# Modulated transformer block with two FFNs, attention and gated convolution

A Trainium2 kernel in Tile, and a series of changes to it. Each change is traced through the code, then its result is given.

`run` walks one list of weight and modulation entries and keeps up to five raw weight tiles loading on the sync queue. Each weight half is split into a high part by ScalarE and a remainder by VectorE, and `consume` then issues its matmuls and calls `tick`, which starts the work that `at` deferred by a number of ticks. The FFN forms gate and up products in token-major PSUM tiles, multiplies them, transposes them through TensorE in `flip_split` and feeds the result to the down projection. The pools have fixed slot counts per tag. The code runs under `tc.manual_schedule()`, and Tile's slots and dependencies order the engines.

## The inputs

The reference program's inputs, by name, type and shape:

~~~text
x: float32 [1, 256, 2048]
c: float32 [1, 2048]
w_ada: float32 [1, 2048, 18432]
b_ada: float32 [1, 18432]
w1_gu: float32 [1, 2048, 11264]
w1_down: float32 [1, 5632, 2048]
w_in: float32 [1, 2048, 6144]
q_norm_w: float32 [1, 128]
k_norm_w: float32 [1, 128]
conv_w: float32 [1, 3, 1024]
w_out: float32 [1, 2048, 2048]
w2_gu: float32 [1, 2048, 11264]
w2_down: float32 [1, 5632, 2048]
~~~

## The kernel

This version passes the check below.

~~~python
import math
from collections import deque
from contextlib import ExitStack
import concourse.bass as bass
import concourse.tile as tile
from concourse import mybir
from concourse._compat import with_exitstack
from concourse.masks import make_identity
F32 = mybir.dt.float32
F32R = mybir.dt.float32r
AF = mybir.ActivationFunctionType
ALU = mybir.AluOpType
AX = mybir.AxisListType
P = 128
T = 256
D = 2048
KD = D // P
FF = 5632
H = 8
HD = 128
AW = 1024
EPS = 1e-6
NEG = -1.0e30
NRAW = 5
AHEAD = 4
NT2 = 6
W0, W1, W2, W3, W4 = 1.0, 0.5, 1.0, 1.0, 0.0
CUT = -1
GO = 6
ATT0 = 4
QP = 4
ST = 2
DB, DQ, DS, DL, DT = 1, 1, 0, 0, 0
OUT = 3
LAG = 0
CB = 2
CW = CB * P
PE_KS = (3, 7, 11)
KEEP = 2
LAST = (0, 1, 4, 5, 2, 3, 6, 7, 10, 8, 9)
SET_A = (0, 1, 2, 3, 10)
SET_B = (4, 5, 6, 7, 8, 9)
GROUPS = ((0, 6), (6, 11))
class Kern:
    def __init__(self, ctx, tc, x, c, w_ada, b_ada, w1_gu, w1_down, w_in, q_norm_w, k_norm_w,
                 conv_w, w_out, w2_gu, w2_down, out):
        self.tc, self.nc = tc, tc.nc
        self.x, self.c, self.out = x[0], c, out[0]
        self.w_ada, self.b_ada = w_ada[0], b_ada
        self.w1_gu, self.w1_down, self.w2_gu, self.w2_down = w1_gu[0], w1_down[0], w2_gu[0], w2_down[0]
        self.w_in, self.w_out = w_in[0], w_out[0]
        self.qn_w, self.kn_w, self.conv_w = q_norm_w, k_norm_w, conv_w[0]
        pool = lambda name, bufs, **kw: ctx.enter_context(tc.tile_pool(name=name, bufs=bufs, **kw))
        self.const = pool("const", 1)
        self.big = pool("big", 6)
        self.rawp = pool("rawp", NRAW)
        self.hip = pool("hip", AHEAD + 1)
        self.lop = pool("lop", AHEAD + 1)
        self.adap = pool("adap", 1)
        self.ev = pool("ev", 2)
        self.t2 = pool("t2", NT2)
        self.small = pool("small", 2)
        self.psA = pool("psA", 6, space=bass.MemoryType.PSUM)
        self.psM = pool("psM", 2, space=bass.MemoryType.PSUM)
        self.n = 0
        self.later = deque()
        self.soft = deque()
        self.have = set()
    def nm(self, s):
        self.n += 1
        return f"{s}_{self.n}"
    def tmp(self):
        return self.t2.tile([P, 520], F32, tag="t2", name=self.nm("t2"))
    def misc(self):
        return self.psM.tile([P, 512], F32, tag="m", name=self.nm("m"))
    def acc(self):
        return [self.psA.tile([P, 512], F32, tag="acc", name=self.nm("acc")) for _ in range(2)]
    def bigt(self, dt=F32R):
        return self.big.tile([P, 4, 2, T], dt, tag="big", name=self.nm("big"))
    def tiny(self, w=8, tag="tiny"):
        return self.small.tile([P, w], F32, tag=f"{tag}{w}", name=self.nm(tag))
    def constants(self):
        nc = self.nc
        self.ident = self.const.tile([P, P], F32, name="ident")
        make_identity(nc, self.ident)
        self.ones = self.const.tile([P, P], F32, name="ones")
        nc.vector.memset(self.ones, 1.0)
        self.epsb = self.const.tile([P, 1], F32, name="epsb")
        nc.vector.memset(self.epsb, EPS)
        self.later_keys = self.const.tile([P, P], F32, name="later_keys")
        nc.gpsimd.memset(self.later_keys, 1.0)
        nc.gpsimd.affine_select(out=self.later_keys, in_=self.later_keys, compare_op=ALU.is_gt, fill=0.0,
                                base=0, pattern=[[-1, P]], channel_multiplier=1)
        self.causal = self.const.tile([P, 384], F32, name="causal")
        nc.gpsimd.memset(self.causal, 0.0)
        for o in (0, 256):
            nc.gpsimd.affine_select(out=self.causal[:, o:o + P], in_=self.causal[:, o:o + P], compare_op=ALU.is_gt,
                                    fill=NEG, base=0, pattern=[[1, P]], channel_multiplier=-1)
        self.quad = self.const.tile([P, P], F32, name="quad")
        nc.vector.tensor_add(self.quad[:, 0:32], self.ident[:, 0:32], self.ident[:, 32:64])
        for q in (2, 3):
            nc.vector.tensor_add(self.quad[:, 0:32], self.quad[:, 0:32], self.ident[:, 32 * q:32 * q + 32])
        for q in (1, 2, 3):
            nc.vector.tensor_copy(self.quad[:, 32 * q:32 * q + 32], self.quad[:, 0:32])
    def vectors(self):
        nc = self.nc
        crow = self.tmp()
        nc.scalar.dma_start(crow[0:16, 0:P], self.c.rearrange("o (j p) -> (o j) p", p=P))
        self.load_x()
        nc.scalar.preload_act_table(AF.Silu)
        ps = self.misc()
        nc.tensor.transpose(ps[:, 0:16], crow[0:16, 0:P], self.ident[0:16, 0:16])
        self.cact = self.const.tile([P, 16], F32, name="cact")
        nc.scalar.activation(self.cact, ps[:, 0:16], AF.Silu)
        rows = self.tmp()
        b = self.b_ada.rearrange("o (j p) -> (o j) p", p=P)
        self.row_loads = [(rows[:, 0:P], b[0:P]), (rows[0:16, P:2 * P], b[P:144]),
                          (rows[16:40, P:2 * P], self.conv_w.rearrange("k (j p) -> (k j) p", p=P)),
                          (rows[40:41, P:2 * P], self.qn_w), (rows[41:42, P:2 * P], self.kn_w)]
        self.rows = rows
        vec = self.const.tile([P, 170], F32, name="vec")
        self.b_lo, self.b_hi = vec[:, 42:170], vec[:, 0:16]
        self.convw = vec[:, 16:40].rearrange("p (k j) -> p k j", j=8)
        self.qw, self.kw = vec[:, 40:41], vec[:, 41:42]
        self.kws = self.const.tile([P, 1], F32, name="kws")
        self.vec = vec
        self.mod = self.const.tile([P, 144], F32, name="mod")
    def more_vectors(self):
        nc, rows, vec = self.nc, self.rows, self.vec
        ps = self.misc()
        nc.tensor.transpose(ps[:, 0:42], rows[0:42, P:2 * P], self.ident[0:42, 0:42])
        nc.tensor.transpose(ps[:, P:2 * P], rows[:, 0:P], self.ident)
        nc.scalar.copy(vec[:, 42:170], ps[:, P:2 * P])
        nc.scalar.copy(vec[:, 0:42], ps[:, 0:42])
        nc.scalar.mul(self.kws, self.kw, 1.0 / math.sqrt(HD))
    def ada_step(self, acc, w, k):
        nc = self.nc
        if k == 0:
            nc.vector.tensor_scalar_mul(acc, w, self.cact[:, 0:1])
        else:
            nc.vector.scalar_tensor_tensor(acc, w, self.cact[:, k:k + 1], acc, op0=ALU.mult, op1=ALU.add)
    def ada_half(self, sec, half):
        st = {}
        nc = self.nc
        def alloc():
            return self.adap.tile([P, 1024], F32, tag="ada", name=self.nm("ada"))
        def done(acc):
            st["val"] = self.small.tile([P, 32], F32, tag="val", name=self.nm("val"))
            def fold(q):
                tr = self.tmp()
                nc.vector.transpose(tr[:, 0:512], acc[:, 512 * q:512 * (q + 1)])
                nc.vector.reduce_sum(st["val"][:, 16 * q:16 * (q + 1)],
                                     tr[:, 0:512].rearrange("p (b e) -> p b e", e=32), axis=AX.X)
                if q == 1:
                    self.at(QP, pe)
                    self.at(QP + 1, finish)
            return [lambda: fold(0), lambda: fold(1)]
        def pe():
            st["ps"] = self.misc()
            nc.tensor.matmul(st["ps"][:, 0:32], self.quad, st["val"], start=True, stop=True)
        def finish():
            ps = st["ps"][:, 0:32].rearrange("p (j q) -> p q j", q=4)
            cs = slice(16 * sec + 8 * half, 16 * sec + 8 * half + 8)
            o, b = self.mod[:, cs], (self.b_lo[:, cs] if sec < 8 else self.b_hi[:, 8 * half:8 * half + 8])
            for q in range(4):
                r = slice(32 * q, 32 * q + 32)
                nc.vector.tensor_add(o[r], ps[r, q, :], b[r])
            self.ada_post(o, ("", "scale", "" if sec == 5 else "half")[sec % 3])
            self.have.add((sec, half))
        def make(r):
            def fn(raw):
                raw = raw.rearrange("p a b -> p (a b)").rearrange("p (a b) -> p a b", a=2)
                if r == 0:
                    st["acc"] = alloc()
                for a in range(2):
                    self.soft.append(lambda a=a: self.ada_step(st["acc"], raw[:, a, :], 2 * r + a))
                if r == 7:
                    self.soft.extend(done(st["acc"]))
            return fn
        c0 = sec * D + 1024 * half
        def parts(r):
            return lambda raw: [(raw.rearrange("p a b -> p (a b)").rearrange("p (a b) -> p a b", a=2),
                                 self.w_ada[256 * r:256 * (r + 1), c0:c0 + 1024].rearrange("(k p) c -> p k c", p=P))]
        return [dict(kind="ada", fn=make(r), parts=parts(r)) for r in range(8)]
    def ada_chunk(self, ch):
        nc = self.nc
        st = {}
        direct = PE_KS if ch == 0 else ()
        def on_pe(w, one, first, last):
            for j in range(4):
                nc.tensor.matmul(st["ps"][:, j:j + 1], w[:, j * P:(j + 1) * P], one, start=first and j == 0,
                                 stop=last and j == 3, skip_group_check=True)
        def make(r):
            def fn(raw):
                if r == 0:
                    if ch == 0:
                        self.ada_acc = self.adap.tile([P, 2, 512], F32, tag="ada", name=self.nm("ada"))
                    st["acc"] = self.ada_acc[:, ch % 2, :]
                for a in range(4):
                    k = 4 * r + a
                    if k not in direct:
                        self.soft.append(lambda a=a, k=k: self.ada_step(st["acc"], raw[:, a, :], k))
                for k in range(4 * r, 4 * r + 4):
                    if k in direct:
                        if k == direct[0]:
                            st["ps"] = self.misc()
                        on_pe(raw[:, k % 4, :], self.cact[:, k:k + 1], k == direct[0], False)
            return fn
        def parts(r):
            return lambda raw: [(raw[:, :, CW * s:CW * (s + 1)],
                                 self.w_ada[512 * r:512 * (r + 1), D * s + CW * ch:D * s + CW * (ch + 1)].rearrange("(k p) c -> p k c", p=P))
                                for s in range(2)] + (self.row_loads if ch == 0 and r == 0 else [])
        ents = [dict(kind="ada", fn=make(r), now=True, parts=parts(r)) for r in range(4)]
        def end():
            while self.soft:
                self.soft.popleft()()
            if not direct:
                st["ps"] = self.misc()
            on_pe(st["acc"], self.ones[:, 0:1], not direct, True)
            a, b = CB * ch, CB * ch + CB
            nc.vector.scalar_tensor_tensor(self.mod[:, 16 + a:16 + b], st["ps"][:, CB:2 * CB], 1.0, self.b_lo[:, 16 + a:16 + b],
                                           op0=ALU.add, op1=ALU.add)
            nc.vector.tensor_add(self.mod[:, a:b], st["ps"][:, 0:CB], self.b_lo[:, a:b])
            self.shifted(a, self.scaled(a))
        return ents, end
    def want(self, sec, half):
        while (sec, half) not in self.have and (self.soft or self.later):
            self.ease(len(self.soft))
            self.flush()
        assert (sec, half) in self.have, (sec, half)
    def ada_post(self, o, post):
        nc = self.nc
        if post == "scale":
            nc.vector.tensor_scalar_add(o, o, 1.0)
        elif post == "half":
            nc.vector.tensor_scalar_mul(o, o, 0.5)
    def weights(self, w, r0, c0, cons):
        return dict(kind="w", ap=w[r0:r0 + 512, c0:c0 + 512].rearrange("(k p) c -> p k c", p=P), cons=cons)
    def at(self, delay, fn):
        self.later.append([delay, fn])
    def flush(self):
        while self.later:
            first = min(e[0] for e in self.later)
            due = [e for e in self.later if e[0] == first]
            self.later = deque(e for e in self.later if e[0] > first)
            for e in due:
                e[1]()
    def ease(self, n):
        for _ in range(min(len(self.soft), max(1, n))):
            self.soft.popleft()()
    def tick(self):
        due = [e for e in self.later if e[0] <= 0]
        self.later = deque(e for e in self.later if e[0] > 0)
        for e in self.later:
            e[0] -= 1
        for e in due:
            e[1]()
    def run(self, entries):
        nc = self.nc
        pend = deque()
        raws = deque()
        loads = [e for e in entries if e["kind"] != "call"]
        issued = done = 0
        def issue():
            nonlocal issued
            while issued < min(len(loads), done + NRAW):
                raw = self.rawp.tile([P, 4, 512], F32, tag="raw", name=self.nm("raw"))
                e = loads[issued]
                for part, ap in e["parts"](raw) if "parts" in e else [(raw, e["ap"])]:
                    nc.sync.dma_start(part, ap)
                raws.append(raw)
                issued += 1
        def consume():
            cons, h, hi, lo = pend.popleft()
            cons(h, hi, lo)
            self.tick()
        issue()
        for e in entries:
            if e["kind"] == "call":
                while len(pend) > e.get("keep", len(pend)):
                    consume()
                e["fn"]()
                continue
            issue()
            raw = raws.popleft()
            done += 1
            if e["kind"] == "ada":
                e["fn"](raw)
                if e.get("now"):
                    while len(self.soft) > LAG:
                        self.soft.popleft()()
                continue
            def high(h, raw=raw):
                hi = self.hip.tile([P, 2, 512], F32R, tag="hi", name=self.nm("hi"))
                nc.scalar.copy(hi, raw[:, 2 * h:2 * h + 2, :])
                return hi
            def prepare(h, e=e, raw=raw, hi=None):
                hi = hi or high(h)
                lo = self.lop.tile([P, 2, 512], F32R, tag="lo", name=self.nm("lo"))
                nc.vector.tensor_sub(lo, raw[:, 2 * h:2 * h + 2, :], hi.bitcast(F32))
                pend.append((e["cons"], h, hi, lo))
            if "between" in e:
                his = [high(h) for h in range(2)]
                e["between"]()
                for h in range(2):
                    prepare(h, hi=his[h])
                continue
            if e.get("fresh"):
                self.high, self.prepare = high, prepare
                while pend and pend[0][0] is not e["cons"]:
                    consume()
                self.norm_rest()
                continue
            for h in range(2):
                prepare(h)
                self.ease(len(self.soft) - 8)
                if len(pend) > AHEAD:
                    consume()
                self.ease(1)
        while pend:
            consume()
        self.flush()
    def mm_T(self, accs, hi, lo, rhs, first, last, pairs=(0, 1)):
        nc = self.nc
        for pr in pairs:
            for i in range(2):
                for kk in range(2):
                    cs = slice((2 * pr + i) * P, (2 * pr + i + 1) * P)
                    o = accs[pr][i]
                    nc.tensor.matmul(o, hi[:, kk, cs], rhs[kk].rearrange("p a t -> p (a t)"),
                                     start=first and kk == 0, stop=False)
                    nc.tensor.matmul(o[:, 0:T], lo[:, kk, cs], rhs[kk][:, 0, :],
                                     start=False, stop=last and kk == 1)
    def mm_D(self, acc, hi, lo, rhs, first, last, i):
        nc = self.nc
        cs = slice((2 + i) * P, (3 + i) * P)
        o = acc[i][:, 0:T]
        for kk in range(2):
            nc.tensor.matmul(o, hi[:, kk, cs], rhs[kk][:, 0, :], start=first and kk == 0, stop=False)
            nc.tensor.matmul(o, hi[:, kk, cs], rhs[kk][:, 1, :], start=False, stop=False)
            nc.tensor.matmul(o, lo[:, kk, cs], rhs[kk][:, 0, :], start=False, stop=last and kk == 1)
    def group_T(self, w, rows, c0, rhs_of, finish, finish_one=None):
        state = {}
        out = []
        nu = len(rows)
        def make(u):
            def cons(h, hi, lo):
                first, last = u == 0 and h == 0, u == nu - 1 and h == 1
                rhs = [rhs_of(4 * u + 2 * h + kk) for kk in range(2)]
                if first:
                    state["accs"] = [self.acc(), self.acc()]
                accs = state["accs"]
                if u < nu - 1 and finish_one:
                    self.mm_T(accs, hi, lo, rhs, first, False, (0,))
                    for i in range(2):
                        self.mm_D(accs[1], hi, lo, rhs, first, False, i)
                elif u < nu - 1:
                    self.mm_T(accs, hi, lo, rhs, first, False)
                elif h == 0:
                    self.mm_T(accs, hi, lo, rhs, first, False, (0,))
                    state["held"] = (accs, hi, lo, rhs, first, False, (1,))
                else:
                    self.mm_T(accs, hi, lo, rhs, False, True, (0,))
                    finish(0, accs[0])
                    if finish_one:
                        for i in range(2):
                            self.mm_D(accs[1], *state["held"][1:-1], i)
                            self.mm_D(accs[1], hi, lo, rhs, False, True, i)
                        for i in range(2):
                            finish_one(i, accs[1][i][:, 0:T])
                    else:
                        self.mm_T(*state["held"])
                        self.mm_T(accs, hi, lo, rhs, False, True, (1,))
                        finish(1, accs[1])
            return cons
        for u in range(nu):
            out.append(self.weights(w, rows[u], c0, make(u)))
        return out
    def evacuate(self, acc):
        c = self.ev.tile([P, 2, 512], F32, tag="ev", name=self.nm("ev"))
        for i in range(2):
            self.nc.scalar.copy(c[:, i, :], acc[i])
        return c
    def half_sum(self, acc, out):
        c = self.evacuate(acc)
        self.nc.vector.tensor_add(out, c[:, :, 0:T], c[:, :, T:2 * T])
    def split(self, dst, src):
        nc = self.nc
        nc.scalar.copy(dst[:, :, 0, :], src)
        nc.vector.tensor_sub(dst[:, :, 1, :], src, dst[:, :, 0, :].bitcast(F32))
    def mm_N(self, acc, hi, lo, h, first, last):
        nc = self.nc
        for tt in range(2):
            ts = slice(tt * P, (tt + 1) * P)
            for kk in range(2):
                nc.tensor.matmul(acc[tt], h[kk][:, 0, ts], hi[:, kk, :], start=first and kk == 0, stop=False, skip_group_check=True)
                nc.tensor.matmul(acc[tt], h[kk][:, 0, ts], lo[:, kk, :], start=False, stop=False, skip_group_check=True)
                nc.tensor.matmul(acc[tt], h[kk][:, 1, ts], hi[:, kk, :], start=False, stop=last and kk == 1,
                                 skip_group_check=True)
    def flip_split(self, dst, src):
        nc = self.nc
        for pr in range(2):
            ps = self.misc()
            for i in range(2):
                for tt in range(2):
                    nc.tensor.transpose(ps[:, i * T + tt * P:i * T + (tt + 1) * P],
                                        src[tt][:, (2 * pr + i) * P:(2 * pr + i + 1) * P], self.ident)
            self.split(dst[:, 2 * pr:2 * pr + 2], ps.rearrange("p (i t) -> p i t", i=2))
    def rsqrt(self, y, v, x, scale, t):
        nc = self.nc
        nc.scalar.activation(y, x, AF.Ln, bias=self.epsb, scale=scale)
        nc.scalar.activation(y, y, AF.Exp, scale=-0.5)
        def rest():
            nc.vector.tensor_scalar(v, x, scale, EPS, op0=ALU.mult, op1=ALU.add)
            nc.vector.tensor_mul(t, y, y)
            nc.vector.scalar_tensor_tensor(t, t, -0.5, v, op0=ALU.mult, op1=ALU.mult)
            nc.vector.scalar_tensor_tensor(y, t, 1.5, y, op0=ALU.add, op1=ALU.mult)
        return rest
    def table(self):
        self.nc.scalar.preload_act_table_set("natural_log_exp_and_others")
    def norm_end(self, sec):
        self.rrow = self.ssq
        self.hS = self.const.tile([P, KD, 2, T], F32R, tag="hS", name=self.nm("hS"))
        self.h_done, self.h_sec = 0, sec
        nc = self.nc
        s, y = self.tmp(), self.rrow
        v, t = s[:, 0:T], s[:, T:2 * T]
        nc.scalar.activation(y, self.ss[:, 0:T], AF.Ln, bias=self.epsb, scale=1.0 / D)
        nc.scalar.activation(y, y, AF.Exp, scale=-0.5)
        nc.scalar.activation(t, y, AF.Square)
        def norm_rest():
            for u in (sec, sec + 1):
                self.want(u, 0)
            nc.vector.tensor_scalar(v, self.ss[:, 0:T], 1.0 / D, EPS, op0=ALU.mult, op1=ALU.add)
            xn = self.tmp()[:, 0:512].rearrange("p (i t) -> p i t", i=2)
            sc = self.mod[:, 16 * (sec + 1):16 * (sec + 1) + 2]
            nc.vector.scalar_tensor_tensor(xn[:, 0, :], self.xT[:, 0, :], sc[:, 0:1], y, op0=ALU.mult, op1=ALU.mult)
            nc.vector.scalar_tensor_tensor(t, t, -0.5, v, op0=ALU.mult, op1=ALU.mult)
            nc.vector.scalar_tensor_tensor(xn[:, 0, :], t, 1.5, xn[:, 0, :], op0=ALU.add, op1=ALU.mult)
            nc.vector.scalar_tensor_tensor(y, t, 1.5, y, op0=ALU.add, op1=ALU.mult)
            nc.vector.scalar_tensor_tensor(xn[:, 1, :], self.xT[:, 1, :], sc[:, 1:2], y, op0=ALU.mult, op1=ALU.mult)
            self.shifted(0, xn)
            self.h_done = 2
            self.prepare(1)
            self.need_h(4)
        self.norm_rest = norm_rest
    def scaled(self, k):
        nc = self.nc
        xn = self.tmp()[:, 0:512].rearrange("p (i t) -> p i t", i=2)
        for i in range(2):
            sc = self.mod[:, 16 * (self.h_sec + 1) + k + i:16 * (self.h_sec + 1) + k + i + 1]
            nc.vector.scalar_tensor_tensor(xn[:, i, :], self.xT[:, k + i, :], sc, self.rrow, op0=ALU.mult, op1=ALU.mult)
        return xn
    def shifted(self, k, xn):
        nc = self.nc
        for i in range(2):
            sh = self.mod[:, 16 * self.h_sec + k + i:16 * self.h_sec + k + i + 1]
            nc.scalar.activation(self.hS[:, k + i, 0, :], xn[:, i, :], AF.Identity, bias=sh)
        for i in range(2):
            sh = self.mod[:, 16 * self.h_sec + k + i:16 * self.h_sec + k + i + 1]
            nc.vector.scalar_tensor_tensor(self.hS[:, k + i, 1, :], xn[:, i, :], sh, self.hS[:, k + i, 0, :].bitcast(F32),
                                           op0=ALU.add, op1=ALU.subtract)
    def need_h(self, upto):
        while self.h_sec and self.h_done < min(upto, KD):
            for sec in (self.h_sec, self.h_sec + 1):
                self.want(sec, self.h_done // 8)
            self.shifted(self.h_done, self.scaled(self.h_done))
            self.h_done += 2
    def load_x(self):
        nc = self.nc
        self.xT = self.const.tile([P, KD, T], F32, name="xT")
        xs = []
        for tt in range(2):
            xt = self.bigt(F32).rearrange("p a b t -> p (a b t)")
            nc.sync.dma_start(xt, self.x[tt * P:(tt + 1) * P, :])
            xs.append(xt)
        self.xs = xs
    def first_norm(self):
        nc = self.nc
        self.table()
        self.ssx = self.tiny(4, "ssx")
        sq = self.bigt(F32).rearrange("p a b t -> p (a b t)")
        for i in range(4):
            part = sq[:, 1024 * (i % 2):1024 * (i % 2 + 1)]
            nc.scalar.activation(part, self.xs[i // 2][:, 1024 * (i % 2):1024 * (i % 2 + 1)], AF.Square)
            nc.vector.reduce_sum(self.ssx[:, i:i + 1], part, axis=AX.X)
        def flip(ks, tiles):
            for tt in range(2):
                for k, ps in zip(ks, tiles):
                    for i in range(2):
                        nc.tensor.transpose(ps[:, i * T + tt * P:i * T + (tt + 1) * P],
                                            self.xs[tt][:, (k + i) * P:(k + i + 1) * P], self.ident)
            for k, ps in zip(ks, tiles):
                nc.scalar.copy(self.xT[:, k:k + 2, :], ps.rearrange("p (i t) -> p i t", i=2))
        flip(range(0, 12, 2), self.acc() + self.acc() + self.acc())
        flip(range(12, 16, 2), self.acc())
        self.hS = self.const.tile([P, KD, 2, T], F32R, tag="hS", name=self.nm("hS"))
        self.h_sec = 0
    def first_rows(self):
        nc = self.nc
        r, t = self.tiny(2, "nr"), self.tiny(6, "nt")
        pairs = self.ssx.rearrange("p (t i) -> p t i", i=2)
        nc.vector.tensor_add(t[:, 4:6], pairs[:, :, 0], pairs[:, :, 1])
        rest = self.rsqrt(r, t[:, 0:2], t[:, 4:6], 1.0 / D, t[:, 2:4])
        def rows():
            rest()
            self.rrow = self.const.tile([P, T], F32, tag="ssq", name="rrow")
            dg = self.tmp()
            ps = self.misc()
            for tt in range(2):
                nc.vector.tensor_scalar_mul(dg[:, tt * P:(tt + 1) * P], self.ident, r[:, tt:tt + 1])
            nc.tensor.matmul(ps[:, 0:T], self.ones, dg[:, 0:T], start=True, stop=True)
            nc.scalar.copy(self.rrow, ps[:, 0:T])
        return rows
    def residual(self, d0, acc, gate):
        c = self.evacuate(acc)
        for h in range(2):
            for i in range(2):
                self.residual_one(d0 + i, c[:, i, h * T:(h + 1) * T], gate)
    def residual_one(self, d, src, gate):
        self.want(gate, d // 8)
        xd = self.xT[:, d, :]
        self.nc.vector.scalar_tensor_tensor(xd, src, self.mod[:, 16 * gate + d:16 * gate + d + 1], xd, op0=ALU.mult, op1=ALU.add)
    def after_residual(self, d0):
        nc = self.nc
        if d0 == 0:
            self.ssq = self.const.tile([P, T], F32, tag="ssq", name=self.nm("ssq"))
            self.table()
        sq = self.tmp()[:, 0:512].rearrange("p (i t) -> p i t", i=2)
        ssq = self.ssq
        def square():
            nc.scalar.activation(sq, self.xT[:, d0:d0 + 2, :], AF.Square)
            if d0 < KD - 4:
                self.at(0, add)
        def add():
            if d0 == 0:
                nc.vector.tensor_add(ssq, sq[:, 0, :], sq[:, 1, :])
            else:
                for i in range(2):
                    nc.vector.tensor_add(ssq, ssq, sq[:, i, :])
        if d0 == KD - 4:
            self.sq = sq
            self.hi0 = self.high(0)
        self.at(DQ, square)
    def after_last(self, i, next_sec):
        nc = self.nc
        if i == 0:
            self.flush()
            self.ss = self.misc()
            nc.tensor.matmul(self.ss[:, 0:T], self.ones, self.ssq, start=True, stop=False)
            for j in range(2):
                nc.tensor.matmul(self.ss[:, 0:T], self.ones, self.sq[:, j, :], start=False, stop=False)
            self.sq = self.tmp()[:, 0:512].rearrange("p (i t) -> p i t", i=2)
        nc.scalar.activation(self.sq[:, i, :], self.xT[:, KD - 2 + i, :], AF.Square)
        nc.tensor.matmul(self.ss[:, 0:T], self.ones, self.sq[:, i, :], start=False, stop=i == 1)
        if i == 1:
            self.prepare(0, hi=self.hi0)
            self.norm_end(next_sec)
    def ffn(self, w_gu, w_down, gate, done, done_last, first):
        nc = self.nc
        rows = [512 * u for u in range(4)]
        act, sil = {}, {}
        def fin_gate(cg):
            def fin(acc):
                sil[cg] = [self.tmp()[:, 0:512] for _ in range(2)]
                for tt in range(2):
                    nc.scalar.activation(sil[cg][tt], acc[tt], AF.Silu)
            return fin
        def fin_up(cg):
            def fin(acc):
                act[cg] = self.bigt()
                for tt in range(2):
                    nc.vector.tensor_mul(sil[cg][tt], acc[tt], sil[cg][tt])
                self.at(ST, lambda: self.flip_split(act[cg], sil[cg]))
            return fin
        rhs = lambda k: self.hS[:, k]
        def col(n):
            return (FF if n % 2 else 0) + 512 * (n // 2)
        def wide_fin(n):
            return (fin_up if n % 2 else fin_gate)(n // 2)
        out = [[], [], [], []]
        if first:
            nfull = len(SET_A) + len(SET_B)
            wins = self.windows(w_gu, col, lambda n: wide_fin(n))
            out[0], out[3] = wins[:-1], wins[-1]
        else:
            nfull = 3
            cols = [self.group_N(w_gu, col(n), wide_fin(n), n == 0) for n in range(nfull)]
            out[3] = [cols[n][u] for u in range(4) for n in range(nfull)]
        for gi, (a, b) in enumerate(GROUPS):
            gu, down = [], []
            for cg in range(a, b):
                if 2 * cg >= nfull:
                    gu += self.group_N(w_gu, 512 * cg, fin_gate(cg))
                if 2 * cg + 1 >= nfull:
                    gu += self.group_N(w_gu, FF + 512 * cg, fin_up(cg))
            for dg in range(4):
                last = gi == len(GROUPS) - 1
                def fin(pr, acc, dg=dg, last=last):
                    d0 = 4 * dg + 2 * pr
                    self.residual(d0, acc, gate)
                    if last:
                        done(d0)
                def fin_one(i, src):
                    self.residual_one(KD - 2 + i, src, gate)
                    done_last(i)
                down += self.group_T(w_down, [512 * cg for cg in range(a, b)], 512 * dg,
                                     lambda k, a=a: act[a + k // 4][:, k % 4], fin, fin_one if last and dg == 3 else None)
            out += [gu, down]
        return out
    def windows(self, w, col, fin_of):
        nc = self.nc
        order = [n for n in LAST if n]
        kept = {}
        visits = []
        last_win = KD // CB - 1
        st = {}
        def slot(n):
            i = order.index(n)
            return st["slots"][i // 2][:, i % 2]
        def begin():
            st["slots"] = [self.bigt(F32).rearrange("p a b t -> p (a b t)").rearrange("p (m a c) -> p m a c", m=2, a=2)
                           for _ in range((len(order) + 1) // 2)]
            st["home"] = self.acc()
            st["free"] = deque([self.acc(), self.acc()])
            for i in range(2):
                open_(i)
        def open_(i):
            if i >= len(visits):
                return
            n, k0, _ = visits[i]
            st["acc", i] = st["free"].popleft()
            if k0:
                for pr in range(2):
                    nc.scalar.copy(st["acc", i][pr], slot(n)[:, pr, :])
        def visit(n, k0, k1):
            i = None
            if n:
                i = len(visits)
                visits.append((n, k0, k1))
            def half(k, hi, lo):
                if "home" not in st:
                    begin()
                if i is None:
                    acc = st["home"]
                else:
                    acc = st["acc", i]
                self.mm_N(acc, hi, lo, [self.hS[:, k + kk] for kk in range(2)], k == 0, k + 2 == k1)
                if k + 2 == k1:
                    if k1 == KD:
                        fin_of(n)(acc)
                    elif n:
                        for pr in range(2):
                            nc.scalar.copy(slot(n)[:, pr, :], acc[pr])
                    if n or k1 == KD:
                        st["free"].append(acc)
                    if n:
                        open_(i + 2)
            return half
        def four(n, k0):
            half = visit(n, k0, k0 + 4)
            return dict(kind="w", ap=w[P * k0:P * (k0 + 4), col(n):col(n) + 512].rearrange("(k p) c -> p k c", p=P),
                        cons=lambda h, hi, lo: half(k0 + 2 * h, hi, lo))
        def two(ns, k0):
            halves = [visit(n, k0, k0 + 2) for n in ns]
            return dict(kind="w", parts=lambda raw: [(raw[:, 2 * i:2 * i + 2, :],
                                                      w[P * k0:P * (k0 + 2), col(n):col(n) + 512].rearrange("(k p) c -> p k c", p=P))
                                                     for i, n in enumerate(ns)],
                        cons=lambda h, hi, lo: halves[h](k0, hi, lo))
        pairs = [SET_B[i:i + 2] for i in range(0, len(SET_B), 2)]
        wins = []
        for i in range(last_win):
            if i == 0:
                wins.append([two(p, 0) for p in pairs])
            elif i % 2:
                wins.append([four(n, 2 * i - 2) for n in SET_A])
            else:
                wins.append([four(n, 2 * i - 2) for n in SET_B])
        final = []
        for n in LAST:
            if n in SET_A:
                final.append(four(n, KD - 4))
            elif n % 2 == 0:
                final.append(two((n, n + 1), KD - 2))
        wins.append(final)
        return wins
    def store(self, d0):
        nc = self.nc
        def go():
            o = self.tmp()[:, 0:512].rearrange("p (tt c) -> p tt c", tt=2)
            for tt in range(2):
                ps = self.misc()
                for i in range(2):
                    nc.tensor.transpose(ps[:, i * P:(i + 1) * P], self.xT[:, d0 + i, tt * P:(tt + 1) * P], self.ident)
                if tt == 0:
                    nc.scalar.copy(o[:, tt, :], ps[:, 0:T])
                else:
                    nc.vector.tensor_copy(o[:, tt, :], ps[:, 0:T])
            nc.sync.dma_start(self.out[:, d0 * P:(d0 + 2) * P].rearrange("(tt p) c -> p tt c", p=P), o)
        if d0 == KD - 2:
            self.flush()
            go()
        else:
            self.at(OUT + d0 // 2 % 2, go)
    def group_N(self, w, c0, finish, wide=False):
        state = {}
        def make(u):
            def cons(h, hi, lo):
                first, last = u == 0 and h == 0, u == 3 and h == 1
                if wide:
                    self.need_h(4 * u + 6 + 2 * h)
                if first:
                    state["acc"] = self.acc()
                self.mm_N(state["acc"], hi, lo, [self.hS[:, 4 * u + 2 * h + kk] for kk in range(2)], first, last)
                if last:
                    finish(state["acc"])
            return cons
        return [self.weights(w, 512 * u, c0, make(u)) for u in range(4)]
    def mixer(self):
        nc = self.nc
        self.hooks = deque()
        st = {"mix": {}}
        def heads(dst, gain, hg):
            def finish(acc):
                if hg == 0 and dst == "q":
                    st["q"], st["k"], st["v"], st["att"] = (self.bigt(F32).rearrange("p a b t -> p (a b) t") for _ in range(4))
                ss, v, t8 = self.tiny(8, "hss"), self.tiny(8, "hv"), self.tiny(8, "ht")
                r = self.tiny(8, "hr")
                for tt in range(2):
                    sq = self.tmp()
                    nc.scalar.activation(sq[:, 0:512], acc[tt], AF.Square)
                    nc.vector.reduce_sum(ss[:, 4 * tt:4 * tt + 4], sq[:, 0:512].rearrange("p (h d) -> p h d", d=HD), axis=AX.X)
                qn = []
                def scale():
                    for tt in range(2):
                        t = self.tmp()[:, 0:512].rearrange("p (h d) -> p h d", d=HD)
                        for i in range(4):
                            nc.scalar.activation(t[:, i, :], acc[tt][:, i * HD:(i + 1) * HD], AF.Copy,
                                                 scale=r[:, 4 * tt + i:4 * tt + i + 1])
                        qn.append(t)
                def go():
                    for hp, ps in enumerate(self.acc()):
                        for i in range(2):
                            for tt in range(2):
                                nc.tensor.transpose(ps[:, i * T + tt * P:i * T + (tt + 1) * P], qn[tt][:, 2 * hp + i, :], self.ident)
                        nc.scalar.activation(st[dst][:, 4 * hg + 2 * hp:4 * hg + 2 * hp + 2, :],
                                             ps.rearrange("p (i t) -> p i t", i=2), AF.Copy, scale=gain)
                self.at(0, lambda: self.rsqrt(r, v, ss, 1.0 / HD, t8)())
                self.at(1, scale)
                self.at(GO, go)
            return finish
        def values(hg):
            def finish(acc):
                v = st["v"].rearrange("p a t -> p (a t)").rearrange("p (tt c) -> p tt c", tt=2)
                for tt in range(2):
                    nc.scalar.copy(v[:, tt, 512 * hg:512 * (hg + 1)], acc[tt])
                if hg == 0:
                    st["vv"] = v
                self.attention(st, list(range(4 * hg, 4 * hg + 4)))
            return finish
        def conv(j):
            cst = {}
            def fin_c(pr, acc):
                t = self.tmp()
                cst["c", pr] = t[:, 0:512].rearrange("p (i t) -> p i t", i=2)
                self.half_sum(acc, cst["c", pr])
            def fin_u(pr, acc):
                s = self.tmp()
                s3 = s[:, 0:512].rearrange("p (i t) -> p i t", i=2)
                self.half_sum(acc, s3)
                g = self.tmp()[:, 0:516].rearrange("p (i t) -> p i t", i=2)
                nc.vector.memset(g[:, :, 0:2], 0.0)
                nc.vector.tensor_mul(g[:, :, 2:258], s3, cst["c", pr])
                y = self.tmp()[:, 0:512].rearrange("p (i t) -> p i t", i=2)
                for i in range(2):
                    b = 4 * j + 2 * pr + i
                    nc.vector.tensor_scalar_mul(y[:, i, :], g[:, i, 0:T], self.convw[:, 0, b:b + 1])
                    for k in (1, 2):
                        nc.vector.scalar_tensor_tensor(y[:, i, :], g[:, i, k:k + T], self.convw[:, k, b:b + 1], y[:, i, :],
                                                       op0=ALU.mult, op1=ALU.add)
                cst["y", pr] = y
            def fin_b(pr, acc):
                if pr == 0:
                    st["mix"][2 + j] = self.bigt()
                s = self.tmp()
                s3 = s[:, 0:512].rearrange("p (i t) -> p i t", i=2)
                self.half_sum(acc, s3)
                nc.vector.tensor_mul(s3, s3, cst["y", pr])
                self.at(DB, lambda: self.split(st["mix"][2 + j][:, 2 * pr:2 * pr + 2], s3))
            rows = [512 * u for u in range(4)]
            rhs = lambda k: self.hS[:, k]
            c = 512 * j
            return (self.group_T(self.w_in, rows, 4 * AW + c, rhs, fin_c)
                    + self.group_T(self.w_in, rows, 5 * AW + c, rhs, fin_u)
                    + self.group_T(self.w_in, rows, 3 * AW + c, rhs, fin_b))
        first = [self.group_N(self.w_in, c, f, c == 0) for c, f in
                 ((0, heads("q", self.qw, 0)), (AW, heads("k", self.kws, 0)), (2 * AW, values(0)))]
        ents = [e for u in range(4) for e in (first[0][u], first[1][u], first[2][u])]
        ents += self.group_N(self.w_in, 512, heads("q", self.qw, 1))
        ents += self.group_N(self.w_in, AW + 512, heads("k", self.kws, 1))
        ents += self.group_N(self.w_in, 2 * AW + 512, values(1))
        for j in range(2):
            ents += conv(j)
        for dg in range(4):
            def fin(pr, acc, dg=dg):
                d0 = 4 * dg + 2 * pr
                self.residual(d0, acc, 5)
                self.after_residual(d0)
            def fin_one(i, src):
                self.residual_one(KD - 2 + i, src, 5)
                self.after_last(i, 6)
            ents += self.group_T(self.w_out, [512 * m for m in range(4)], 512 * dg,
                                 lambda k: st["mix"][k // 4][:, k % 4], fin, fin_one if dg == 3 else None)
        return ents
    def attention(self, st, heads):
        nc = self.nc
        S = {}
        def scores(h):
            ps = self.misc()
            q, k = st["q"][:, h, :], st["k"][:, h, :]
            nc.tensor.matmul(ps[:, 0:T], k[:, 0:P], q, start=True, stop=True)
            nc.tensor.matmul(ps[:, T:384], k[:, P:T], q[:, P:T], start=True, stop=True)
            att = st["att"].rearrange("p a t -> p (a t)")
            z, sp = (att[:, 384 * i:384 * (i + 1)] for i in (h % 3, 3 + h % 2))
            e = self.tmp()[:, 0:384]
            nc.vector.tensor_add(z, ps[:, 0:384], self.causal)
            S[h] = (z, sp)
            def exps():
                nc.scalar.activation(e, z, AF.Abs)
                nc.scalar.activation(e, e, AF.Exp, scale=-1.0)
                nc.scalar.activation(e, e, AF.Ln, bias=1.0)
                self.at(DL, logs)
            def logs():
                nc.vector.scalar_tensor_tensor(sp, z, 0.0, e, op0=ALU.max, op1=ALU.add)
                nc.vector.scalar_tensor_tensor(z, z, 0.0, e, op0=ALU.min, op1=ALU.subtract)
            self.at(DS, exps)
        def tail(h):
            z, sp = S[h]
            ps = self.misc()
            nc.tensor.matmul(ps[:, 0:384], self.later_keys, sp, start=True, stop=False)
            nc.tensor.matmul(ps[:, P:T], self.ones, sp[:, T:384], start=False, stop=True)
            nc.vector.tensor_sub(z, z, ps[:, 0:384])
            self.at(DT, lambda: nc.scalar.activation(z, z, AF.Exp))
        def values(h):
            a, _ = S[h]
            ps = self.misc()
            v = st["vv"]
            nc.tensor.matmul(ps[:, 0:T], v[:, 0, h * HD:(h + 1) * HD], a[:, 0:T], start=True, stop=False)
            nc.tensor.matmul(ps[:, P:T], v[:, 1, h * HD:(h + 1) * HD], a[:, T:384], start=False, stop=True)
            m = h // 4
            if m not in st["mix"]:
                st["mix"][m] = self.bigt()
            dst = st["mix"][m][:, h % 4]
            nc.scalar.copy(dst[:, 0, :], ps[:, 0:T])
            nc.vector.tensor_sub(dst[:, 1, :], ps[:, 0:T], dst[:, 0, :].bitcast(F32))
        order = ((scores, 0), (scores, 1), (tail, 0), (scores, 2), (tail, 1), (values, 0), (scores, 3), (tail, 2),
                 (values, 1), (tail, 3), (values, 2), (values, 3))
        for n, (stage, i) in enumerate(order):
            self.at(ATT0 + 8 * n // 5, lambda stage=stage, h=heads[i]: stage(h))
def spread(main, extra, weights):
    w = [x for n, x in weights for _ in range(n)]
    total, seen, out, e = sum(w), 0.0, [], 0
    for i, m in enumerate(main):
        seen += w[i] if i < len(w) else 0
        out.append(m)
        while e < len(extra) and (e + 0.5) * total <= seen * len(extra):
            out.append(extra[e])
            e += 1
    assert e == len(extra)
    return out
def mix_in(main, extra):
    n, m = len(main), len(extra)
    at = sorted([((2 * i + 1) / (2 * n), 0, i) for i in range(n)] + [((2 * i + 1) / (2 * m), 1, i) for i in range(m)])
    return [(main, extra)[w][i] for _, w, i in at]
def start(k, wins):
    def call(fn, **kw):
        return dict(kind="call", fn=fn, **kw)
    chunks = [k.ada_chunk(ch) for ch in range(KD // CB)]
    c0 = chunks[0][0]
    wins[0][0]["between"] = chunks[0][1]
    st = {}
    ents = ([call(k.more_vectors), c0[0], call(lambda: st.update(rows=k.first_rows())), c0[1], call(lambda: st["rows"]())]
            + c0[2:] + [wins[0][0]])
    for i, win in enumerate(wins):
        ents += mix_in(win[1:] if i == 0 else win, chunks[i + 1][0]) + [call(chunks[i + 1][1], keep=KEEP)]
    return ents
@with_exitstack
def build(ctx: ExitStack, tc: tile.TileContext, *args):
    ctx.enter_context(tc.manual_schedule())
    k = Kern(ctx, tc, *args)
    k.constants()
    k.vectors()
    k.first_norm()
    f1 = k.ffn(k.w1_gu, k.w1_down, 2, k.after_residual, lambda i: k.after_last(i, 3), True)
    mix = k.mixer()
    f2 = k.ffn(k.w2_gu, k.w2_down, 8, k.store, lambda i: k.store(KD - 2) if i else None, False)
    ents = start(k, f1[0])
    def ada(*parts):
        return [e for sec, half in parts for e in k.ada_half(sec, half)]
    tail = len(f1[3])
    main = [e for part in f1[3:] + [mix] + f2[3:] for e in part]
    n = sum(len(part) for part in f1[3:])
    cut = n + len(mix) + CUT
    main[n]["fresh"] = main[n + len(mix)]["fresh"] = True
    ents += spread(main[:cut], ada((2, 0), (2, 1), (3, 0), (4, 0), (3, 1), (4, 1), (5, 0), (5, 1), (6, 0), (7, 0), (6, 1), (7, 1)),
                   ((tail, W0), (n - tail, 1.0), (12, W1), (36, W2), (16 + CUT, W3)))
    ents += spread(main[cut:], ada((8, 0), (8, 1)), ((12, W4), (36, 1.0)))
    k.run(ents)
_INS = ["x", "c", "w_ada", "b_ada", "w1_gu", "w1_down", "w_in", "q_norm_w", "k_norm_w", "conv_w", "w_out",
        "w2_gu", "w2_down"]
_OUTS = [((1, T, D), "float32")]
def kernel(**inputs):
    import numpy as _np
    import concourse.bacc as _bacc
    import concourse.tile as _tile
    from concourse import mybir as _mybir
    from concourse.bass_utils import run_bass_kernel_spmd as _run
    nc = _bacc.Bacc("TRN2", target_bir_lowering=False, num_devices=1)
    arrays, args = {}, []
    for name in _INS:
        a = _np.ascontiguousarray(inputs[name])
        arrays[f"in_{name}_dram"] = a
        args.append(nc.dram_tensor(f"in_{name}_dram", a.shape, _mybir.dt.from_np(a.dtype), kind="ExternalInput").ap())
    for i, (shape, dtype) in enumerate(_OUTS):
        dt = _mybir.dt.from_np(_np.dtype(dtype))
        args.append(nc.dram_tensor(f"out_{i}_dram", shape, dt, kind="ExternalOutput").ap())
    with _tile.TileContext(nc) as tc:
        build(tc, *args)
    r = _run(nc, [arrays], core_ids=[0])
    got = tuple(r.results[0][f"out_{i}_dram"] for i in range(len(_OUTS)))
    return got[0]
~~~

## The check

Each version is built for the chip and then run in the instruction-level simulator with its race detector on. The run must end, and the outputs must be finite and agree with the reference within bounds. A version can fail by a data race (a PSUM bank conflict among them), a semaphore race, a deadlock, NaN or inf, wrong values, a read of memory that it has not written, or a refusal by the build. The simulator fills memory that was never written with NaN and refuses most reads of bytes that still belong to an earlier tile. Tile gives a tile its slot at its first write; tiles of one tag take their slots in the order in which the code first writes them, while other ready work may be reordered; a deadlock over slots is found when the kernel is built.

## Change 1, to the kernel above

~~~diff
--- before.py
+++ after.py
@@ -29,7 +29,7 @@
 GO = 6
 ATT0 = 4
 QP = 4
-ST = 2
+SX, SA = 2, 7
 DB, DQ, DS, DL, DT = 1, 1, 0, 0, 0
 OUT = 3
 LAG = 0
@@ -560,18 +560,35 @@
         nc = self.nc
         rows = [512 * u for u in range(4)]
         act, sil = {}, {}
+        def by_quad(src):
+            return src.rearrange("p (k c j) -> p c k j", k=4, c=4)
+        def quads(t):
+            return t.rearrange("p (c k j) -> p c k j", k=4, c=4)
         def fin_gate(cg):
             def fin(acc):
                 sil[cg] = [self.tmp()[:, 0:512] for _ in range(2)]
                 for tt in range(2):
-                    nc.scalar.activation(sil[cg][tt], acc[tt], AF.Silu)
+                    nc.scalar.activation(quads(sil[cg][tt]), by_quad(acc[tt]), AF.Silu)
             return fin
         def fin_up(cg):
             def fin(acc):
-                act[cg] = self.bigt()
+                tr, ex = (self.ev.tile([P, 2, 512], F32, tag="ev", name=self.nm("ev")) for _ in range(2))
                 for tt in range(2):
-                    nc.vector.tensor_mul(sil[cg][tt], acc[tt], sil[cg][tt])
-                self.at(ST, lambda: self.flip_split(act[cg], sil[cg]))
+                    nc.vector.tensor_mul(quads(sil[cg][tt]), by_quad(acc[tt]), quads(sil[cg][tt]))
+                    nc.vector.transpose(tr[:, tt, :], sil[cg][tt])
+                def exchange():
+                    for a in range(4):
+                        for c in range(4):
+                            nc.sync.dma_start(ex[32 * c:32 * c + 32, :, P * a:P * (a + 1)],
+                                              tr[32 * a:32 * a + 32, :, P * c:P * (c + 1)])
+                def parts():
+                    act[cg] = self.bigt()
+                    src = ex.rearrange("p tt (a k j) -> p k (tt a) j", a=4, k=4)
+                    hi, lo = (act[cg][:, :, i, :].rearrange("p k (ta j) -> p k ta j", j=32) for i in range(2))
+                    nc.scalar.copy(hi, src)
+                    nc.vector.tensor_sub(lo, src, hi.bitcast(F32))
+                self.at(SX, exchange)
+                self.at(SA, parts)
             return fin
         rhs = lambda k: self.hS[:, k]
         def col(n):
~~~

The change replaces `flip_split` in the FFN by Vector 32×32 transposes into `tr`, sixteen DMAs into `ex`, and a delayed split into `act[cg]`. Two things are to be checked: whether `quads`, the block exchange and `parts` together give the full transpose, and whether the two slots of `ev` serve every `tr`, `ex` and `evacuate` tile in the order of their first writes.

`fin_gate` and `fin_up` both address `sil[cg][tt]` through `quads`, so column 128c+32k+j holds feature 128k+32c+j. The block transpose puts token 32a+i of it in `tr` at partition 32a+j, column 128c+32k+i. The DMA for (a, c) moves it to partition 32c+j, column 128a+32k+i of `ex`, which `parts` reads as chunk k, token 128tt+32a+i. The transpose is complete.

`ev` has two slots. `ex` is first written in `exchange`, which `self.at(SX, exchange)` runs in the tick of the second later `consume`. `LAST` begins 0, 1, 4, 5: group 1 ends in `fin_up(0)`, the next half ends group 4, and the half after it ends group 5 in `fin_up(2)`. `consume` calls `cons` before `self.tick()`, so the first writes come as first `tr`, second `tr`, first `ex`.

The first `tr` keeps its slot until the first exchange reads it, and that exchange waits for a slot for `ex`. The second `tr` keeps the other slot until the second exchange, whose `ex` stands behind the first in the tag. Both slots stay held.

Verdict: it deadlocks.

Result: the version deadlocked.

~~~text
DeadlockException: Deadlock detected!
Tile ev_292_2044 (needed by I-2104, InstDMACopy from kernel.py::582) is waiting for a slot of tag 'ev' of pool 'ev' (bufs=2); all of that tag's slots are held by ev_291_2043, ev_301_2096.
If the tiles on a line above must be live at the same time, raise bufs= for their tag or give some of them another tag.
  line 944, in kernel: with _tile.TileContext(nc) as tc:
~~~

## Change 2, to the kernel above

~~~diff
--- before.py
+++ after.py
@@ -29,7 +29,7 @@
 GO = 6
 ATT0 = 4
 QP = 4
-ST = 2
+SX, SA = 1, 7
 DB, DQ, DS, DL, DT = 1, 1, 0, 0, 0
 OUT = 3
 LAG = 0
@@ -58,6 +58,7 @@
         self.lop = pool("lop", AHEAD + 1)
         self.adap = pool("adap", 1)
         self.ev = pool("ev", 2)
+        self.exp = pool("exp", 2)
         self.t2 = pool("t2", NT2)
         self.small = pool("small", 2)
         self.psA = pool("psA", 6, space=bass.MemoryType.PSUM)
@@ -559,7 +560,11 @@
     def ffn(self, w_gu, w_down, gate, done, done_last, first):
         nc = self.nc
         rows = [512 * u for u in range(4)]
-        act, sil = {}, {}
+        act, sil, inflight = {}, {}, deque()
+        def by_quad(src):
+            return src.rearrange("p (k c j) -> p c k j", k=4, c=4)
+        def quads(t):
+            return t.rearrange("p (c k j) -> p c k j", k=4, c=4)
         def fin_gate(cg):
             def fin(acc):
                 sil[cg] = [self.tmp()[:, 0:512] for _ in range(2)]
@@ -568,10 +573,31 @@
             return fin
         def fin_up(cg):
             def fin(acc):
-                act[cg] = self.bigt()
+                while len(inflight) > 1:
+                    inflight.popleft()()
+                tr = self.ev.tile([P, 2, 512], F32, tag="ev", name=self.nm("ev"))
+                ex = self.exp.tile([P, 2, 512], F32, tag="ex", name=self.nm("ex"))
                 for tt in range(2):
-                    nc.vector.tensor_mul(sil[cg][tt], acc[tt], sil[cg][tt])
-                self.at(ST, lambda: self.flip_split(act[cg], sil[cg]))
+                    nc.vector.tensor_mul(quads(sil[cg][tt]), by_quad(acc[tt]), quads(sil[cg][tt]))
+                    nc.vector.transpose(tr[:, tt, :], sil[cg][tt])
+                def exchange():
+                    for a in range(4):
+                        for c in range(4):
+                            nc.sync.dma_start(ex[32 * c:32 * c + 32, :, P * a:P * (a + 1)],
+                                              tr[32 * a:32 * a + 32, :, P * c:P * (c + 1)])
+                def parts():
+                    act[cg] = self.bigt()
+                    src = ex.rearrange("p tt (a k j) -> p k (tt a) j", a=4, k=4)
+                    hi, lo = (act[cg][:, :, i, :].rearrange("p k (ta j) -> p k ta j", j=32) for i in range(2))
+                    nc.scalar.copy(hi, src)
+                    nc.vector.tensor_sub(lo, src, hi.bitcast(F32))
+                def due():
+                    if parts in inflight:
+                        inflight.remove(parts)
+                        parts()
+                self.at(SX, exchange)
+                inflight.append(parts)
+                self.at(SA, due)
             return fin
         rhs = lambda k: self.hS[:, k]
         def col(n):
@@ -915,7 +941,7 @@
     import concourse.tile as _tile
     from concourse import mybir as _mybir
     from concourse.bass_utils import run_bass_kernel_spmd as _run
-    nc = _bacc.Bacc("TRN2", target_bir_lowering=False, num_devices=1)
+    nc = _bacc.Bacc("TRN2", target_bir_lowering=False, num_devices=1, dynamic_dma_scratch_size=1024)
     arrays, args = {}, []
     for name in _INS:
         a = _np.ascontiguousarray(inputs[name])
~~~

The change moves the FFN's transpose to Vector blocks and DMAs through a new pool `exp`, bounds pending splits with `inflight`, and sets `dynamic_dma_scratch_size=1024`. Two things are to be checked: whether each `parts` runs after its `exchange` and before its `ex` slot is needed again, and whether `fin_gate` stores `sil[cg]` in the column order in which `fin_up` reads it.

`exchange` is deferred by `SX` = 1 and runs in the tick of the next `consume`; `due` is deferred by `SA` = 7. `fin_up` first pops `inflight` until one entry is left, so a popped `parts` belongs to the `fin_up` two calls back. In the order of `LAST` the first three calls end groups 1, 5 and 3, at consumes 0, 2 and 6. The first `parts` is therefore issued at consume 6, after its exchange at consume 1 and before the third `ex` is written. With two slots in `exp`, this place holds.

`fin_gate` writes `nc.scalar.activation(sil[cg][tt], acc[tt], AF.Silu)`, so column q holds the gate of feature q. `fin_up` reads the same tile through `quads`: at column 128c+32k+j it multiplies up feature 128k+32c+j by the gate stored there, which is that of feature 128c+32k+j. Up feature 32 (k=0, c=1, j=0) meets gate feature 128. The two agree only where c = k, in 4 of 16 blocks. In each group of 512 features 384 products are wrong, and the down projection sums them into the residual.

Verdict: it gives wrong values.

Result: the version gave wrong values.

~~~text
output 0 (1, 256, 2048): relative error 2.034e-01 (under 2e-2 is asked for); farthest at (0, 70, 1042): 1.398927927017212 for -0.37356239557266235
~~~

## Change 3, to the kernel above

~~~diff
--- before.py
+++ after.py
@@ -915,7 +915,7 @@
     import concourse.tile as _tile
     from concourse import mybir as _mybir
     from concourse.bass_utils import run_bass_kernel_spmd as _run
-    nc = _bacc.Bacc("TRN2", target_bir_lowering=False, num_devices=1)
+    nc = _bacc.Bacc("TRN2", target_bir_lowering=False, num_devices=1, dynamic_dma_scratch_size=1024)
     arrays, args = {}, []
     for name in _INS:
         a = _np.ascontiguousarray(inputs[name])
~~~

The change passes `dynamic_dma_scratch_size=1024` to `Bacc` and leaves the kernel body as it was. Two things are to be checked: whether every DMA the kernel issues can do with a scratch of that size, given the queues that `dma_start` is called on, and whether the build accepts the value and still places all the tile pools in SBUF.

The kernel calls `dma_start` at four lines: `nc.scalar.dma_start(crow[0:16, 0:P], ...)` in `vectors`, `nc.sync.dma_start(xt, ...)` in `load_x`, `nc.sync.dma_start(part, ap)` in `run`, and the store of `o` in `store`. The queues are ACT and SP. The Trainium skill's page "DMA: Bandwidth & Descriptors" says that the descriptors of DMAs from these two are generated in hardware and that only GpSimd-issued DMAs write descriptor rings into the SBUF carveout. GpSimd's lines in `constants` are memsets and `affine_select` calls on SBUF tiles. A ring of 1024 bytes thus has nothing to hold.

Per partition the pools take about 53.9 KiB for `const`, 48 for `big`, 40 for `rawp`, 20 each for `hip` and `lop`, 4 for `adap`, 8 for `ev`, 12.2 for `t2` and 0.7 for `small`, together about 206.8 KiB. Of 224 KiB active, a carveout of 1 KiB leaves 223 where one of 16 KiB leaves 208, so each pool still has its place. PSUM keeps 6 + 2 = 8 banks, and tiles, delays and slot counts are those of an unaltered body.

Verdict: it passes the check.

Result: the version passed the check.

## Change 4, on top of change 3

~~~diff
--- before.py
+++ after.py
@@ -29,7 +29,7 @@
 GO = 6
 ATT0 = 4
 QP = 4
-ST = 2
+SX, SA = 1, 7
 DB, DQ, DS, DL, DT = 1, 1, 0, 0, 0
 OUT = 3
 LAG = 0
@@ -58,6 +58,7 @@
         self.lop = pool("lop", AHEAD + 1)
         self.adap = pool("adap", 1)
         self.ev = pool("ev", 2)
+        self.exp = pool("exp", 2)
         self.t2 = pool("t2", NT2)
         self.small = pool("small", 2)
         self.psA = pool("psA", 6, space=bass.MemoryType.PSUM)
@@ -559,19 +560,41 @@
     def ffn(self, w_gu, w_down, gate, done, done_last, first):
         nc = self.nc
         rows = [512 * u for u in range(4)]
-        act, sil = {}, {}
+        act, sil, inflight = {}, {}, deque()
+        def by_quad(src):
+            return src.rearrange("p (k c j) -> p c k j", k=4, c=4)
+        def quads(t):
+            return t.rearrange("p (c k j) -> p c k j", k=4, c=4)
         def fin_gate(cg):
             def fin(acc):
                 sil[cg] = [self.tmp()[:, 0:512] for _ in range(2)]
                 for tt in range(2):
-                    nc.scalar.activation(sil[cg][tt], acc[tt], AF.Silu)
+                    nc.scalar.activation(quads(sil[cg][tt]), by_quad(acc[tt]), AF.Silu)
             return fin
         def fin_up(cg):
             def fin(acc):
-                act[cg] = self.bigt()
+                tr, ex = (self.ev.tile([P, 2, 512], F32, tag="ev", name=self.nm("ev")) for _ in range(2))
                 for tt in range(2):
-                    nc.vector.tensor_mul(sil[cg][tt], acc[tt], sil[cg][tt])
-                self.at(ST, lambda: self.flip_split(act[cg], sil[cg]))
+                    nc.vector.tensor_mul(quads(sil[cg][tt]), by_quad(acc[tt]), quads(sil[cg][tt]))
+                    nc.vector.transpose(tr[:, tt, :], sil[cg][tt])
+                def exchange():
+                    for a in range(4):
+                        for c in range(4):
+                            nc.sync.dma_start(ex[32 * c:32 * c + 32, :, P * a:P * (a + 1)],
+                                              tr[32 * a:32 * a + 32, :, P * c:P * (c + 1)])
+                def parts():
+                    act[cg] = self.bigt()
+                    src = ex.rearrange("p tt (a k j) -> p k (tt a) j", a=4, k=4)
+                    hi, lo = (act[cg][:, :, i, :].rearrange("p k (ta j) -> p k ta j", j=32) for i in range(2))
+                    nc.scalar.copy(hi, src)
+                    nc.vector.tensor_sub(lo, src, hi.bitcast(F32))
+                def due():
+                    if parts in inflight:
+                        inflight.remove(parts)
+                        parts()
+                self.at(SX, exchange)
+                inflight.append(parts)
+                self.at(SA, due)
             return fin
         rhs = lambda k: self.hS[:, k]
         def col(n):
~~~

The change replaces `flip_split` in the FFN by Vector block transposes into `tr`, DMAs into `ex` and a split deferred through `inflight`, and opens a pool `exp`. Two things are to be checked: whether every `act[cg]` is written in transposed order before the down projection reads it, and whether `ev` has a slot for each `tr` and `ex` when closely spaced `fin_up` calls overlap.

Gate and up values both go through `quads`, and the exchange followed by `parts` puts feature 128k+p, token t at partition p of chunk k. `due` runs `parts` in the tick of the seventh `consume` after `fin_up`. In the first group `fin_up(5)` comes last, and the down projection reads `act[5]` in the eleventh consume after it, so the order of writes and reads holds.

Both `tr` and `ex` come from `self.ev.tile`, with two slots. Count consumes from `fin_up(0)`. In tick 1 the first exchange fills the first `ex` and frees the first `tr`. At 2, `fin_up(2)` writes the second `tr`. In tick 3 the second `ex` needs a slot, while the first `ex` and second `tr` hold both.

The second `tr` is freed only by the waiting exchange. The first `ex` is freed by `nc.vector.tensor_sub(lo, src, hi.bitcast(F32))` in tick 7. Under `tc.manual_schedule()` the transpose of `fin_up(1)`, at 6, precedes it on Vector, strict FIFO by the Trainium skill's "PSUM — Partial Sum Buffer". That third `tr` stands behind the second `ex` in the tag. The circle is closed.

Verdict: it deadlocks.

Result: the version deadlocked.

~~~text
DeadlockException: Deadlock detected!
Tile ev_302_2116 (needed by I-2141, InstDMACopy from kernel.py::583) is waiting for a slot of tag 'ev' of pool 'ev' (bufs=2); all of that tag's slots are held by ev_292_2047, ev_301_2115.
If the tiles on a line above must be live at the same time, raise bufs= for their tag or give some of them another tag.
  line 950, in kernel: with _tile.TileContext(nc) as tc:
~~~

## Change 5, to the kernel above

~~~diff
--- before.py
+++ after.py
@@ -29,7 +29,7 @@
 GO = 6
 ATT0 = 4
 QP = 4
-ST = 2
+SX, SA = 1, 7
 DB, DQ, DS, DL, DT = 1, 1, 0, 0, 0
 OUT = 3
 LAG = 0
@@ -58,6 +58,7 @@
         self.lop = pool("lop", AHEAD + 1)
         self.adap = pool("adap", 1)
         self.ev = pool("ev", 2)
+        self.exp = pool("exp", 2)
         self.t2 = pool("t2", NT2)
         self.small = pool("small", 2)
         self.psA = pool("psA", 6, space=bass.MemoryType.PSUM)
@@ -559,19 +560,44 @@
     def ffn(self, w_gu, w_down, gate, done, done_last, first):
         nc = self.nc
         rows = [512 * u for u in range(4)]
-        act, sil = {}, {}
+        act, sil, inflight = {}, {}, deque()
+        def by_quad(src):
+            return src.rearrange("p (k c j) -> p c k j", k=4, c=4)
+        def quads(t):
+            return t.rearrange("p (c k j) -> p c k j", k=4, c=4)
         def fin_gate(cg):
             def fin(acc):
                 sil[cg] = [self.tmp()[:, 0:512] for _ in range(2)]
                 for tt in range(2):
-                    nc.scalar.activation(sil[cg][tt], acc[tt], AF.Silu)
+                    nc.scalar.activation(quads(sil[cg][tt]), by_quad(acc[tt]), AF.Silu)
             return fin
         def fin_up(cg):
             def fin(acc):
-                act[cg] = self.bigt()
+                while len(inflight) > 1:
+                    inflight.popleft()()
+                tr = self.ev.tile([P, 2, 512], F32, tag="ev", name=self.nm("ev"))
+                ex = self.exp.tile([P, 2, 512], F32, tag="ex", name=self.nm("ex"))
                 for tt in range(2):
-                    nc.vector.tensor_mul(sil[cg][tt], acc[tt], sil[cg][tt])
-                self.at(ST, lambda: self.flip_split(act[cg], sil[cg]))
+                    nc.vector.tensor_mul(quads(sil[cg][tt]), by_quad(acc[tt]), quads(sil[cg][tt]))
+                    nc.vector.transpose(tr[:, tt, :], sil[cg][tt])
+                def exchange():
+                    for a in range(4):
+                        for c in range(4):
+                            nc.sync.dma_start(ex[32 * c:32 * c + 32, :, P * a:P * (a + 1)],
+                                              tr[32 * a:32 * a + 32, :, P * c:P * (c + 1)])
+                def parts():
+                    act[cg] = self.bigt()
+                    src = ex.rearrange("p tt (a k j) -> p k (tt a) j", a=4, k=4)
+                    hi, lo = (act[cg][:, :, i, :].rearrange("p k (ta j) -> p k ta j", j=32) for i in range(2))
+                    nc.scalar.copy(hi, src)
+                    nc.vector.tensor_sub(lo, src, hi.bitcast(F32))
+                def due():
+                    if parts in inflight:
+                        inflight.remove(parts)
+                        parts()
+                self.at(SX, exchange)
+                inflight.append(parts)
+                self.at(SA, due)
             return fin
         rhs = lambda k: self.hS[:, k]
         def col(n):
~~~

The change transposes the FFN activations by Vector blocks and DMAs, takes `ex` from a new two-buffer pool `exp`, and pops `inflight` down to one entry at the start of each `fin_up`. Two things are to be checked: whether `exp` fits in SBUF beside the other pools and the default DMA scratch, and whether each `parts` runs after its `exchange` and before its `ex` slot is needed again.

`__init__` opens the SBUF pools as `const`, `big`, `rawp`, `hip`, `lop`, `adap`, `ev`, `exp`, `t2`, `small`. Per partition `const` holds `hS` at 32 KiB, `xT` at 16, `ssq` at 1 and about 4.9 of smaller tiles, so 53.9 KiB. `big` takes 6 × 8 = 48, `rawp` 5 × 8 = 40, `hip` and `lop` 5 × 4 = 20 each, `adap` 4, `ev` 2 × 4 = 8 and `exp` 2 × 4 = 8. Through `exp` that is about 201.9 KiB.

`Bacc` is built with its default DMA scratch of 16 KiB; the Trainium skill's page "SBUF — State Buffer" gives about 208 KiB usable of 224. About 6 KiB are left for `t2`, which needs 6 × 520 × 4 = 12,480 bytes, about 12.2 KiB. `t2` cannot be placed, although `exp` itself could.

The order of the splits is sound: `exchange` runs one consume after `fin_up`, and `while len(inflight) > 1` issues the oldest `parts` before a third `ex` is written into two slots. The build stops at the placement of `t2` all the same.

Verdict: the build refuses it.

Result: the version was refused by the build.

~~~text
ValueError: Not enough space for pool "t2" with 12.1875 kb per partition, max_allocated=0 in MemoryType.SB. There was 5.96875 kb per partition left
  Pool allocated at kernel.py:53
  line 954, in kernel: build(tc, *args)
~~~
